# Transformer layer with sigmoid attention, gated recurrent mixer, output gates and feed-forward

A Trainium2 kernel in Tile, and a series of changes to it. Each change is traced through the code, then its result is given.

The kernel runs one layer over 1024 tokens of width 1024, with activations held in [128, 1024] tiles of tag `"s"` (40 slots) and [128, 512] tiles of tag `"h"` (10 slots). Most fp32 matmul operands are split into a high part copied by ScalarE and a low part subtracted by VectorE, and `three` sums three TensorE products in PSUM. Weights pass through the `raw`, `whi` and `wlo` tags of `wts`, two slots each, while a `Stream` of fill jobs is stepped between attention and recurrence blocks. Tile makes the semaphores and gives out the slots, and the NoSync edges of `after`, `in_turn` and `open_block` add an issue order. The gates and the feed-forward use seven-product block schemes, and a last RMS scaling in `finish_tokens` writes `OUT`.

## The inputs

The reference program's inputs, by name, type and shape:

~~~text
x: float32 [1, 1024, 1024]
norm1_g: float32 [1, 1024]
w_in: float32 [1, 1024, 5632]
b_gate: float32 [1, 2048]
lb_logits: float32 [2, 512]
hg_norm_g: float32 [1, 512]
w_o_sb: float32 [1, 512, 1024]
w_o_hg: float32 [1, 512, 1024]
w_out: float32 [1, 1024, 1024]
norm2_g: float32 [1, 1024]
w_ff1: float32 [1, 1024, 4096]
w_ff2: float32 [1, 4096, 1024]
final_g: float32 [1024]
~~~

## The kernel

This version passes the check below. Parts that the changes do not touch are left out, as marked.

~~~python
from collections import deque
from contextlib import ExitStack
import concourse.bass as bass
import concourse.tile as tile
from concourse import mybir
from concourse._compat import with_exitstack
from concourse.masks import make_identity
F32 = mybir.dt.float32
F32R = mybir.dt.float32r
I32 = mybir.dt.int32
U8 = mybir.dt.uint8
AF = mybir.ActivationFunctionType
ALU = mybir.AluOpType
AX = mybir.AxisListType
PSUM = bass.MemoryType.PSUM
NOSYNC = mybir.DependencyInfo(mybir.DependencyClass.NoSync, mybir.DependencyReason.DATA)
P = 128
T = 1024
D = 1024
NT = T // P
KT = D // P
SBW = 512
HGW = 512
NHS = 8
DHS = 64
NHG = 4
FF = 4096
NG = FF // 512
EPS = 1e-6
C_Q, C_K, C_V = 0, 512, 1024
C_F, C_I, C_QH, C_GH = 1536, 2048, 2560, 3072
C_GA, C_GB = 3584, 4608
# ... lines 33 to 50 left out
):
    nc = tc.nc
    X = x[0]
    OUT = out[0]
    W_IN, W_OSB, W_OHG, W_OUT = w_in[0], w_o_sb[0], w_o_hg[0], w_out[0]
    W_F1, W_F2 = w_ff1[0], w_ff2[0]
    N_FULL, N_HALF = 40, 10
    AHEAD = 2
    cpool = ctx.enter_context(tc.tile_pool(name="consts", bufs=1))
    small = ctx.enter_context(tc.tile_pool(name="small", bufs=2))
    spool = ctx.enter_context(tc.tile_pool(name="slots", bufs=N_FULL))
    hpool = ctx.enter_context(tc.tile_pool(name="halves", bufs=N_HALF))
    wpool = ctx.enter_context(tc.tile_pool(name="wts", bufs=2))
    psum = ctx.enter_context(tc.tile_pool(name="psum", bufs=8, space=PSUM))
    def slot(name, dt=F32):
        return spool.tile([P, 1024], dt, tag="s", name=name)
    def slot_n(name, n, dt=F32):
        if n <= 512:
            return hpool.tile([P, 512], dt, tag="h", name=name)
        return slot(name, dt)
    def bank(name):
        return psum.tile([P, 512], F32, tag="p", name=name)
    class Lane:
        def __init__(self):
            self.ends = []
            self.last = None
            self.gates = ()
    lanes = {"main": Lane(), "fill": Lane()}
    cur = ["main"]
    def after(ins, earlier):
        if earlier is not None and earlier.ins is not ins.ins:
            tc.add_manual_dep(ins.ins, earlier.ins.name, NOSYNC, reason="issue order")
        return ins
    def open_block(name):
        cur[0] = name
        lane = lanes[name]
        lane.gates = (lane.last,)
        if name == "main":
            lane.ends.append(lane.last)
        else:
            ends = lanes["main"].ends
            lane.gates += tuple(ends[-AHEAD : len(ends) - AHEAD + 1])
    def pe(ins):
        lane = lanes[cur[0]]
        for g in lane.gates:
            after(ins, g)
        lane.last = ins
        return ins
    def matmul(*a, **k):
        return pe(nc.tensor.matmul(*a, **k))
    def transpose(dst, src):
        return pe(nc.tensor.transpose(dst, src, ident))
    last_load = [None]
    def load(dst, src):
        last_load[0] = after(nc.sync.dma_start(dst, src), last_load[0])
    last_lo = [None]
    turns = {"on": False, "act": None, "dve": None}
    def in_turn(engine, ins):
        if turns["on"]:
            after(ins, turns[engine])
            turns[engine] = ins
        return ins
    def act(ins):
        return in_turn("act", ins)
    def dve(ins):
        return in_turn("dve", ins)
    def hi_copy(dst, src):
        return in_turn("act", nc.scalar.copy(dst, src))
    def lo_sub(dst, src, hi):
        return in_turn(
            "dve",
            nc.vector.tensor_tensor(out=dst, in0=src, in1=hi.bitcast(F32), op=ALU.subtract),
        )
    def hi_lo(h, l, src, hi_behind=None):
        after(hi_copy(h, src), hi_behind)
        return lo_sub(l, src, h)
    def mul(out, a, b):
        return dve(nc.vector.tensor_tensor(out=out, in0=a, in1=b, op=ALU.mult))
    def halves():
        return ((i, slice(i * 512, (i + 1) * 512)) for i in range(2))
    ident = cpool.tile([P, P], F32, tag="ident", name="ident")
# ... lines 132 to 135 left out
    expo = cpool.tile([P, NT], F32, tag="expo", name="expo")
    nc.gpsimd.memset(expo, -0.5)
    xt = []
    def load_x(tb):
        xt.append(slot(f"x{tb}"))
        load(xt[tb], X[tb * P : (tb + 1) * P, :])
    NPR = 44
    prm = cpool.tile([P, NPR], F32, tag="prm", name="prm")
# ... lines 144 to 152 left out
    def load_vectors(i, j):
        prow[i] = slot_n(f"prow{i}", P)[:, 0:P]
        r0 = 0
        for src, n in vectors[i:j]:
            load(prow[i][r0 : r0 + n, :], src.rearrange("(a b) -> a b", b=P))
            r0 += n
    def turn_vectors(i, j):
        c0, n = (sum(n for _, n in v) for v in (vectors[:i], vectors[i:j]))
        pt = bank(f"ppar{i}")
        open_block("main")
        pe(nc.tensor.transpose(pt[:, :n], prow[i][0:n], ident[:n, :n]))
        nc.vector.tensor_copy(prm[:, c0 : c0 + n], pt[:, :n])
    G1, G2, BG, LB0, LB1, HGN = 0, 8, 16, 32, 36, 40
    lb = cpool.tile([P, 4], F32, tag="lb", name="lb")
    oml = cpool.tile([P, 4], F32, tag="oml", name="oml")
    lmx = small.tile([P, 4], F32, tag="lmx", name="lmx")
    le = small.tile([P, 8], F32, tag="le", name="le")
    def lower_bounds():
        nc.vector.tensor_tensor(
            out=lmx, in0=prm[:, LB0 : LB0 + 4], in1=prm[:, LB1 : LB1 + 4], op=ALU.max
        )
        for j in range(2):
# ... lines 175 to 184 left out
        nc.vector.tensor_scalar(
            out=oml, in0=lb, scalar1=-1.0, scalar2=1.0, op0=ALU.mult, op1=ALU.add
        )
    def inv_rms(ssq, n, inv, name):
        y = small.tile([P, n], F32, tag=f"rs_y{n}", name=f"{name}_y", bufs=4)
        nc.gpsimd.tensor_scalar(
            out=ssq, in0=ssq, scalar1=inv, scalar2=EPS, op0=ALU.mult, op1=ALU.add
        )
        nc.gpsimd.tensor_tensor(out=y, in0=ssq, in1=expo[:, :n], op=ALU.pow)
        return y
    last_evac = [None]
    def token_rstd(src, name, scr):
        ssq = small.tile([P, 1], F32, tag="ssq1", name=f"{name}_ss", bufs=4)
        in_turn(
            "act", after(nc.scalar.activation(scr, src, AF.Square, accum_out=ssq), last_evac[0])
        )
        return inv_rms(ssq, 1, 1.0 / D, name)
    class Acts:
        def __init__(self, name):
            self.name = name
            self.t = {}
        def make(self, half, kp):
            self.t[half, kp] = (
# ... lines 208 to 242 left out
    class Quads:
        def __init__(self):
            self.raw, self.hl, self.s1 = {}, {}, []
            self.later = deque()
# ... lines 247 to 284 left out
        def first_lo(self, n=4):
            for _ in range(n):
                self.last_lo = lo_sub(*self.later.popleft())
        def split(self, i, kp, src):
            self.hl[i, kp] = h, l = tuple(slot(f"sq{n_}{i}{kp}", F32R) for n_ in "hl")
            self.last_lo = hi_lo(h, l, src)
        def tt(self, pr, n, out, a, b, op):
# ... lines 292 to 298 left out
            )
        def sums(self, pr, n, kp):
            r = self.raw
            if pr == 0:
                self.s1.append(slot(f"sq1{kp}"))
            self.tt(pr, n, self.s1[kp], r[1, kp], r[1, kp + 2], ALU.add)
            self.tt(pr, n, r[0, kp], self.s1[kp], r[0, kp], ALU.subtract)
# ... lines 306 to 311 left out
        def sum_form(self, i, kps=range(2)):
# ... lines 313 to 320 left out
            for kp in kps:
                self.split(i, kp, src[kp])
        def form(self, i, k):
            h, l = self.hl[i, k // 2]
            c = (k % 2) * 512
            return h[:, c : c + 512], l[:, c : c + 512]
    class Unit:
        late = False
        roomy = ()
        def split_t(self):
            pass
        def __init__(self, name, pieces, wide=False):
            self.name = name
            self.pieces = pieces
            self.wide = wide
            self.raw = None
            self.hl = None
        def load(self, upto=None):
            self.raw = self.raw or []
            for i, dmas in list(enumerate(self.pieces))[len(self.raw) : upto]:
                if i in self.roomy:
                    r = slot(f"{self.name}r{i}")
                else:
                    r = wpool.tile([P, 1024], F32, tag="raw", name=f"{self.name}r{i}")
                for lo_c, n, src in dmas:
                    kt = src.shape[1]
                    dst = r.rearrange("p (k c) -> p k c", k=kt)
                    load(dst[:, :, lo_c : lo_c + n], src)
                self.raw.append(r)
        def split(self, upto=None, hi_behind=None):
            self.load(upto)
            self.hl = self.hl or []
            for i, r in list(enumerate(self.raw))[len(self.hl) : upto]:
                if self.wide:
                    h = slot(f"{self.name}h{i}", F32R)
                    l = slot(f"{self.name}l{i}", F32R)
                else:
                    h = wpool.tile([P, 1024], F32R, tag="whi", name=f"{self.name}h{i}")
                    l = wpool.tile([P, 1024], F32R, tag="wlo", name=f"{self.name}l{i}")
                after(hi_lo(h, l, r, hi_behind), last_lo[0])
                self.hl.append((h, l))
    def cols_unit(name, parts):
        dmas, c = [], 0
        for mat, c0, n in parts:
# ... lines 365 to 367 left out
    class Stream:
        def __init__(self):
            self.jobs = []
            self.pos = 0
            self.gen = None
        def add(self, units, body):
            self.jobs.append((units, body))
            return len(self.jobs)
        def _start(self):
            units, body = self.jobs[self.pos]
            for u in units:
                u.split()
            if self.pos > 0 and not units[-1].late and not self.late_next():
                self.prefetch()
            self.gen = body()
        def late_next(self):
            return any(u.late for us, _ in self.jobs[self.pos + 1 : self.pos + 2] for u in us)
        def prefetch(self):
            nxt = []
            for us, _ in self.jobs[self.pos + 1 :]:
                nxt += [u for u in us if u.hl is None]
                if len(nxt) >= 2:
                    break
            if nxt:
                nxt[0].split(hi_behind=lanes["fill"].last)
                nxt[0].split_t()
            if len(nxt) > 1:
                nxt[1].load()
        def step(self):
            if self.gen is None:
                if self.pos >= len(self.jobs):
                    return False
                self._start()
            open_block("fill")
            if next(self.gen, StopIteration) is StopIteration:
                self.gen = None
                self.pos += 1
            return True
        def advance(self, n, upto):
            for _ in range(n):
                if self.pos >= upto or not self.step():
                    return
        def finish(self, upto):
            while self.pos < upto:
                if not self.step():
                    return
    st = Stream()
    def three(ps, wh, wl, xh, xl, first, last, goes_on=False):
        matmul(ps, wh, xh, start=first, stop=False, skip_group_check=goes_on)
        matmul(ps, wh, xl, start=False, stop=False, skip_group_check=goes_on)
        matmul(ps, wl, xh, start=False, stop=last, skip_group_check=goes_on)
    def proj_half(ps, hl, mov, nk, half, wcol=lambda k: k * P, ts=slice(0, 512)):
        wh, wl = hl
        for kt in range(nk):
# ... lines 422 to 436 left out
    def token_steps(name, unit, acts, tbs, epilogue):
        for tb in tbs:
# ... lines 439 to 447 left out
            yield
    def wide_unit(name, mat, c0):
        return Unit(
            name,
# ... lines 452 to 465 left out
    xn = Acts("xn")
    def norm1(tbs):
        for tb in tbs:
            t = xt[tb]
            r = token_rstd(t, f"n1_{tb}", slot(f"n1scr{tb}"))
            in_turn(
                "dve",
                nc.vector.tensor_scalar(out=t, in0=t, scalar1=r, scalar2=None, op0=ALU.mult),
            )
    vt, qk, osb = {}, {}, {}
    def v_epilogue(quad):
        def ep(ps, tb):
            if tb % 2 == 0:
                vt[quad, tb // 2] = slot(f"V{quad}_{tb // 2}", F32R)
            V = vt[quad, tb // 2].rearrange("p (t h s d) -> p t h s d", t=2, h=4, s=2)
# ... lines 481 to 486 left out
    def qk_epilogue(h):
        def ep(ps, half):
            if half == 0:
                qk[h] = tuple(slot(f"{n}{h}", F32R) for n in ("QH", "QL", "KS"))
            QH, QL, KS = qk[h]
# ... lines 492 to 532 left out
    QB_ORDER = (7, 0, 6, 1, 5, 2, 4, 3)
# ... lines 534 to 536 left out
    def scores(h, qb):
        open_block("main")
        nk = (qb + 1) * P
        QH, QL, KS = qk[h]
        bt, rm = slot_n(f"bt{h}_{qb}", nk), slot_n(f"rm{h}_{qb}", nk)
        for s0 in range(0, nk, 512):
            m = min(nk - s0, 512)
            n = max(m, 256)
            z = bank(f"z{h}_{qb}_{s0}")
            for i, Q in enumerate((QH, QL)):
                matmul(
                    z[:, :n],
                    Q[:, qb * P : (qb + 1) * P],
                    KS[:, s0 : s0 + n],
                    start=i == 0,
                    stop=i == 1,
                )
            c0, e = int(s0 == 0), m - (s0 + m == nk)
            nc.scalar.activation(
                rm[:, s0 + c0 - 1 : s0 + m - 1], z[:, c0:m], AF.Sigmoid, scale=-0.125
            )
            nc.scalar.activation(bt[:, s0 : s0 + e], z[:, :e], AF.Sigmoid, scale=0.125)
        lastsel[0] = nc.gpsimd.memset(bt[:, nk - 1 : nk], 0.0)
        zs[h, qb] = (bt, rm)
    bits = cpool.tile([P, 1024], U8, tag="bits", name="bits")
    nc.gpsimd.memset(bits, 0)
    nc.vector.tensor_copy(bits[:, 1024 - P - 1 : 1023], ident)
    def weights(h, qb):
# ... lines 565 to 568 left out
        for i, (a, b) in enumerate(parts):
# ... lines 570 to 580 left out
            mul(bt[:, a:b], bt[:, a:b], rm[:, a:b])
    def turn(h, qb, between):
        open_block("main")
        bt, rm = zs.pop((h, qb))
# ... lines 585 to 667 left out
    def i_job(h):
        unit = wide_unit(f"wi{h}", W_IN, C_I + h * P)
        def ep(ps, tb):
            for j in range(2):
                if tb == 0:
                    hg[h + j, "v"] = slot(f"v{h + j}")
                nc.scalar.copy(hg[h + j, "v"][:, tb * P : (tb + 1) * P], ps[:, j * P : (j + 1) * P])
        return st.add([unit], lambda: token_steps(f"pji{h}", unit, xn, range(NT), ep))
    def silu_epilogue(h, key):
        def ep(ps, half):
            t = hg_slot(h, key, half)
            nc.scalar.activation(t, ps, AF.Sigmoid)
            mul(t, ps, t)
        return ep
    j_hg = {}
    def hg_jobs(h):
        for key, c0, ep in (
            ("f", C_F, f_epilogue(h)),
            ("q", C_QH, silu_epilogue(h, "q")),
        ):
            u = cols_unit(f"w{key}{h}", [(W_IN, c0 + h * P, P)])
            j_hg[h] = proj_jobs([(f"pj{key}{h}", u, ep)], xn)
        if h % 2 == 0:
            j_hg[h] = i_job(h)
    hg_jobs(0)
    ones = cpool.tile([P, P], F32R, tag="ones", name="ones")
    nc.gpsimd.memset(ones.bitcast(F32), 1.0)
    masks = []
    def make_masks():
        mscr = slot_n("mscr", 4 * P, I32)
        m_x, m_s, m_gt, m_odd = (mscr[:, i * P : (i + 1) * P] for i in range(4))
        nc.gpsimd.iota(m_x, pattern=[[1, P]], base=0, channel_multiplier=0)
        nc.gpsimd.iota(m_s, pattern=[[0, P]], base=0, channel_multiplier=1)
        nc.vector.tensor_tensor(out=m_gt, in0=m_x, in1=m_s, op=ALU.is_gt)
# ... lines 702 to 722 left out
    LEVEL_SHARE = (4, 4.5, 4.5, 3.2, 3.2, 3.2, 2.6, 2.6)
    TAIL_SHARE = (1.5, 2.5, 2, 2, 1.5, 1.5)
    def hg_levels(h):
        dec, k, q = (hg[h, n] for n in ("pp", "k", "q"))
        sc = hg[h, "sc"] = slot(f"sc{h}")
        def scores_of(name):
            open_block("main")
            banks = []
            for half in range(2):
                S = bank(f"{name}_{half}")
# ... lines 733 to 743 left out
        def sums_of(pairs):
# ... lines 745 to 747 left out
            for c0 in range(0, n, 512):
                S = bank(f"{name}_{c0}")
# ... lines 750 to 765 left out
        for l in range(7):
            H = 1 << l
# ... lines 768 to 784 left out
            else:
                open_block("main")
                S = bank(f"sl{h}_{l}")
# ... lines 788 to 821 left out
    def hg_tail(h):
        dec, k, q, v, sc = (hg.pop((h, n)) for n in ("pp", "k", "q", "v", "sc"))
        o = ohg[h] = slot(f"o{h}")
        fc = small.tile([P, NT], F32, tag="fc", name=f"fc{h}")
# ... lines 826 to 860 left out
        for half in range(2):
            open_block("main")
            po = bank(f"pho{h}_{half}")
            ssq = small.tile([P, 4], F32, tag="ssq4", name=f"hss{h}_{half}")
# ... lines 865 to 888 left out
    class Split:
        def __init__(self, name):
            self.name = name
            self.t = {}
        def put(self, i, src, half_=None):
            if i not in self.t:
                self.t[i] = tuple(slot(f"{self.name}{n}{i}", F32R) for n in "hl")
            cs = slice(0, 1024) if half_ is None else slice(half_ * 512, (half_ + 1) * 512)
            h, l = self.t[i]
            hi_lo(h[:, cs], l[:, cs], src[:, cs])
# ... lines 899 to 904 left out
    scratch = ctx.enter_context(
        tc.tile_pool(name="scratch", bufs=1, space=bass.MemoryType.DRAM)
    )
    def dram(name, shape):
        return scratch.tile(shape, F32, tag=name, name=name)
    def half(name, dt=F32):
        return hpool.tile([P, 512], dt, tag="h", name=name)
    def add(out, a, b):
        return dve(nc.vector.tensor_tensor(out=out, in0=a, in1=b, op=ALU.add))
    def sub(out, a, b):
        return dve(nc.vector.tensor_tensor(out=out, in0=a, in1=b, op=ALU.subtract))
# ... lines 916 to 925 left out
    def out_weight_sums():
        b11, b12, b21, b22 = (out_block(i, j) for i in range(2) for j in range(2))
        for i, src in ((1, b11), (3, b12), (2, b22), (4, b21)):
            after(nc.gpsimd.dma_start(tw[i], src), lastsel[0])
            yield
        for i, src in ((1, b12), (3, b22), (2, tw[1]), (4, tw[2])):
            after(nc.gpsimd.dma_start(tw[i], src, accum_op=ALU.add), lastsel[0])
            yield
# ... lines 934 to 938 left out
    class RawUnit(Unit):
        late = True
        def __init__(self, name, cols):
            dmas = [[(0, P, W_IN[:, cs].rearrange("(k p) c -> p k c", p=P))] for cs in cols]
            super().__init__(name, dmas)
        def split(self, upto=None, hi_behind=None):
            if self.hl is not None:
                return
            self.load()
            ra, rb = self.raw
            h, l = (
                wpool.tile([P, 1024], F32R, tag=t, name=f"{self.name}{t}") for t in ("whi", "wlo")
            )
            hi_lo(h, l, ra, hi_behind)
            sub(rb, ra, rb)
            sub(rb[:, 512:], rb[:, 512:], rb[:, 0:512])
            self.hl = [(h, l)]
        def split_t(self):
            if len(self.hl) == 1:
                t = slot(f"{self.name}t", F32R)
                self.hl.append((t[:, 0:512], t[:, 512:]))
                hi_lo(*self.hl[1], self.raw[1][:, 512:])
    def raw_job(name, cols, pd, c11, begin=None, middle=None):
        u = RawUnit(name, cols)
        def steps_of(ps, wt, w0, half_, k0, start):
            wh, wl = u.hl[wt]
            for k in range(4):
                c = (w0 + k) * P
                xh, xl = xn.mov(k0 + k, half_)
                three(
                    ps, wh[:, c : c + P], wl[:, c : c + P], xh, xl, start and k == 0, k == 3, True
                )
                if k % 2 == 1:
                    yield
        def body():
            p1, p14 = (half(f"{n}_{name}") for n in ("p1", "p14"))
            ps, p4 = bank(f"pga{name}"), bank(f"pgq{name}")
            if begin:
                begin()
            yield from steps_of(ps, 0, 0, 0, 0, True)
            nc.scalar.copy(p1, ps)
            nc.scalar.dma_start(pd[:, 0, :], p1)
            if len(u.hl) == 1:
                u.split_t()
            st.prefetch()
            yield from steps_of(p4, 1, 0, 1, 4, True)
            add(p14, p1, p4)
            if middle:
                middle()
            nc.gpsimd.dma_start(pd[:, 1, :], p14)
            yield from steps_of(ps, 0, 4, 0, 4, False)
            c11(ps)
        return st.add([u], body)
    def gate_job(cb):
        def begin():
            if cb >= 6:
                load_g1(cb - 6)
        def middle():
            if cb == 3 or cb == KT - 1:
                whole_input(1, int(cb == KT - 1))
        def c11(ps):
            g1 = half(f"g1_{cb}")
            nc.scalar.activation(g1, ps, AF.Sigmoid, bias=gate_bias(0, cb))
            nc.scalar.dma_start(gd[cb], g1)
            if cb >= 4:
                a_sb.put(cb - 4, osb[cb - 4])
        cols = [gate_cols(w, cb) for w in range(2)]
        return raw_job(f"wga{cb}", cols, pd[cb], c11, begin, middle)
    def g_cols(h):
        return slice(C_GH + h * P, C_GH + (h + 1) * P)
    def g_job(j):
        def c11(ps):
            t = half(f"sg{j}")
            nc.scalar.activation(t, ps, AF.Sigmoid)
            mul(t, ps, t)
            nc.scalar.dma_start(hgd[j], t)
        return raw_job(f"wgg{j}", [g_cols(2 * j), g_cols(2 * j + 1)], hpd[j], c11)
# ... lines 1016 to 1020 left out
    WAIT = 6
# ... lines 1022 to 1026 left out
    def sum_forms():
        raw = whole
        def split(m, kp, src):
            forms[m, kp] = tuple(slot(f"gs{n}{m}{kp}", F32R) for n in "hl")
            hi_lo(*forms[m, kp], src)
# ... lines 1032 to 1064 left out
    def sb_job(cp):
        src = W_OSB[:, cp * 256 : (cp + 1) * 256].rearrange("(k p) c -> p k c", p=P)
        unit = Unit(f"wo0{cp}", [[(0, 256, src)]])
        def body():
            if cp == 0:
                side.append(sum_forms())
            for j in range(2):
# ... lines 1072 to 1075 left out
                for i, cs in halves():
# ... lines 1077 to 1082 left out
                    if i == 0:
                        mul(g1, ps, g1)
                        nc.gpsimd.dma_start(yd[cb][:, i, :], g1)
                    else:
                        y = half(f"ys{cb}")
                        nc.scalar.copy(y, ps)
                        nc.scalar.dma_start(yd[cb][:, i, :], y)
        return st.add([unit], body)
    j_raw, j_g = [], []
    hg_jobs(1)
    j_fill = j_hg[1]
    j_g.append(g_job(0))
    hg_jobs(2)
    j_raw += [gate_job(0), gate_job(1)]
    hg_jobs(3)
    j_g.append(g_job(1))
    j_raw += [gate_job(cb) for cb in range(len(j_raw), KT)]
    j_sb = [sb_job(cp) for cp in range(4)]
    class SumPair:
        roomy = ()
        def tile(self, tag, name, dt=F32):
            if tag in self.roomy:
                return slot(name, dt)
            return wpool.tile([P, 1024], dt, tag=tag, name=name)
        def __init__(self, name, cols):
            self.cb = name
            self.cols = cols
        def load(self):
            cb = self.cb
            self.raw = [self.tile("raw", f"wg{cb}r{i}") for i in range(2)]
            for i, s_, which in ((0, 0, 0), (0, 1, 1), (1, 1, 1)):
                load(
                    self.raw[i][:, s_ * 512 : (s_ + 1) * 512].rearrange("p (k c) -> p k c", k=4),
                    W_IN[i * 512 : (i + 1) * 512, self.cols[which]].rearrange(
                        "(k p) c -> p k c", p=P
                    ),
                )
        def sums(self):
            r0, r1 = self.raw
            s0, s1 = slice(0, 512), slice(512, 1024)
            sub(r0[:, s0], r0[:, s1], r0[:, s0])
            sub(r1[:, s0], r1[:, s1], r0[:, s0])
            sub(r0[:, s1], r1[:, s1], r0[:, s1])
        def casts(self, behind=None):
            cb = self.cb
            r0, r1 = self.raw
            s0, s1 = slice(0, 512), slice(512, 1024)
            h, l = (self.tile(t, f"{t}g{cb}", F32R) for t in ("whi", "wlo"))
            after(hi_lo(h, l, r1), behind)
            self.w = {6: (h[:, s0], l[:, s0]), 3: (h[:, s1], l[:, s1])}
            h, l = (slot(f"tg{n}{cb}", F32R) for n in "hl")
            after(hi_lo(h, l, r0), behind)
            self.w.update({5: (h[:, s0], l[:, s0]), 7: (h[:, s1], l[:, s1])})
        def split(self, behind=None):
            self.sums()
            self.casts(behind)
        def product(self, i, ps, start):
            open_block("fill")
            wh, wl = self.w[i]
            for k in range(4):
                c = k % 2 * 512
                xh, xl = (t[:, c : c + 512] for t in forms[i, k // 2])
                ws = slice(k * P, (k + 1) * P)
                three(ps, wh[:, ws], wl[:, ws], xh, xl, start and k == 0, k == 3, True)
        def x6(self):
            self.X = bank(f"gX{self.cb}")
            self.product(6, self.X, True)
            self.u2 = half(f"gu{self.cb}")
            self.u2_sum = add(self.u2, self.p[:, 0:512], self.X)
        def y5(self):
            self.Y = bank(f"gY{self.cb}")
            self.product(5, self.Y, True)
        def x7(self):
            self.product(7, self.X, False)
        def x7_sums(self):
            p1, p14 = self.p[:, 0:512], self.p[:, 512:1024]
            add(p1, p1, self.X)
            add(p14, p14, self.X)
        def y5_sum(self):
            add(self.p[:, 0:512], self.p[:, 0:512], self.Y)
        def y3(self):
            self.product(3, self.Y, False)
        def y3_sum(self):
            add(self.u2, self.u2, self.Y)
    class HgPair(SumPair):
        def __init__(self, j):
            self.j = j
            super().__init__(f"h{j}", [g_cols(2 * j + i) for i in range(2)])
        def load_sums(self):
            self.p, self.g11 = slot(f"prh{self.j}"), half(f"g11r{self.j}")
            load(self.p.rearrange("p (k t) -> p k t", k=2), hpd[self.j])
            load(self.g11, hgd[self.j])
# ... lines 1175 to 1181 left out
        def first_quarter(self):
            self.times(0, slice(0, 512), self.g11)
        def late_sigmoids(self):
            self.s = [self.sigmoid(self.p[:, c : c + 512]) for c in (0, 512)]
# ... lines 1186 to 1190 left out
        def early_times(self):
            g = self.sigmoid(self.u2)
            mul(self.u2, self.u2, g)
            self.times(1, slice(0, 512), self.u2)
        def put(self, i, half_):
            a_hg.put(2 * self.j + i, ohg[2 * self.j + i], half_)
    class GatePair(SumPair):
        def __init__(self, cb):
            super().__init__(cb, [gate_cols(w, cb) for w in range(2)])
        def load(self):
            cb = self.cb
            super().load()
            self.wo = half(f"wor{cb}")
            load(
                self.wo.rearrange("p (k c) -> p k c", k=4),
                W_OHG[:, cb * P : (cb + 1) * P].rearrange("(k p) c -> p k c", p=P),
            )
        def load_sums(self):
            cb = self.cb
            self.p, self.y = slot(f"pr{cb}"), slot(f"yr{cb}")
            for t, d in ((self.p, pd), (self.y, yd)):
                load(t.rearrange("p (k t) -> p k t", k=2), d[cb])
        def casts(self, behind=None):
            super().casts(behind)
            h, l = (half(f"wo{n}{self.cb}", F32R) for n in "hl")
            hi_lo(h, l, self.wo)
            self.hg = h, l
        def hg_product(self, i):
            open_block("fill")
            ps = bank(f"pyh{self.cb}_{i}")
            for _ in proj_half(ps, self.hg, a_hg.mov, 4, i):
                pass
            return ps
        def gate(self, t, which):
            act(nc.scalar.activation(t, t, AF.Sigmoid, bias=gate_bias(which, self.cb)))
        def x7_gates(self):
            self.gate(self.p[:, 0:512], 1)
            self.gate(self.p[:, 512:1024], 0)
# ... lines 1229 to 1235 left out
        def y3_gate(self):
            self.gate(self.u2, 1)
# ... lines 1238 to 1243 left out
        def out(self, i, y):
            kp, j = self.cb // 2, self.cb % 2
            if self.cb < 4:
# ... lines 1247 to 1250 left out
                return
            def put(m, t):
                nc.gpsimd.dma_start(fd[m][kp - 2][:, j, :], t)
            a, b = gp[self.cb - 4].y, self.y
            a11, a21, a12, a22 = (t[:, c : c + 512] for t in (a, b) for c in (0, 512))
            if i == 1:
# ... lines 1257 to 1264 left out
                else:
                    out_operands(m=["2"], last=a11)
                put("1", s1)
            else:
                put("b", a12)
                s4 = self.p[:, 512:1024]
                add(s4, a12, a11)
                put("4", s4)
    gp = [GatePair(cb) for cb in range(KT)]
    summed = [HgPair(0), HgPair(1)] + [gp[4 * i + j] for j in range(4) for i in range(2)]
    def gates():
        h0, h1, v0, v1 = summed[:4]
        turns.update(on=True, act=None, dve=None)
        h1.load_sums()
        h1.roomy, v0.roomy = ("whi", "wlo"), ("raw",)
        h1.sums()
        h0.first_quarter()
        h1.casts()
        v0.load()
        v1.load()
        v0.load_sums()
        h1.first_quarter()
        v0.sums()
        h0.x6()
        h0.put(0, 0)
        h1.put(0, 0)
        v0.casts()
        h0.y5()
        h0.y5_sum()
        v1.sums()
        h0.x7()
        h0.x7_sums()
        h0.late_sigmoids()
        h1.x6()
        h0.late_times()
        h0.y3()
        h0.y3_sum()
        h0.put(1, 1)
        h0.put(0, 1)
        h1.y5()
        h1.y5_sum()
        h0.early_times()
        h1.x7()
        h1.x7_sums()
        h1.late_sigmoids()
        h0.put(1, 0)
        v0.x6()
        h1.late_times()
        v1.load_sums()
        v1.casts()
        h1.y3()
        h1.y3_sum()
        v0.y5()
        v0.y5_sum()
        h1.put(1, 1)
        h1.early_times()
        v0.x7()
        v0.x7_sums()
        v0.x7_gates()
        h1.put(0, 1)
        h1.put(1, 0)
        v0.y3()
        turns["on"] = False
        summed[4].load()
        v1.x6()
        v0.y3_sum()
        v0.y3_gate()
        v0.late_half()
        v0.early_half()
        for v, n, m in zip(summed[3:], summed[4:] + [None], summed[5:] + [None] * 2):
            if v is not v1:
                v.x6()
            v.y5()
            if n:
                n.split(v.u2_sum)
                n.load_sums()
                if m:
                    m.load()
            else:
                out_form["11"].split()
                out_operands(["2"])
            v.x7()
            v.y5_sum()
            v.x7_sums()
            v.x7_gates()
# ... lines 1350 to 1355 left out
    hn = Quads()
    hsrc, hd, rms, scaled = {}, {}, {}, {}
    g2b = [None]
    def norm2_sums(tb, parts=1):
        hsrc[tb] = slot(f"hn{tb}")
        n = D // parts
        sums = []
        for i in range(parts):
            cs = slice(i * n, (i + 1) * n)
            ssq = small.tile([P, 1], F32, tag="ssq1", name=f"n2_{tb}_ss{i}", bufs=4)
            act(nc.scalar.activation(hsrc[tb][:, cs], hres[tb][:, cs], AF.Square, accum_out=ssq))
            sums.append(ssq)
        for ssq in sums[1:]:
            nc.gpsimd.tensor_tensor(out=sums[0], in0=sums[0], in1=ssq, op=ALU.add)
        rms[tb] = inv_rms(sums[0], 1, 1.0 / D, f"n2_{tb}")
    def norm2_scale(tb, parts=1):
        n = D // parts
        for i in range(parts):
            cs = slice(i * n, (i + 1) * n)
            if tb < 4:
                scaled[tb] = act(
                    nc.scalar.activation(
                        hsrc[tb][:, cs], hres[tb][:, cs], AF.Identity, scale=rms[tb]
                    )
                )
                continue
            scaled[tb] = dve(
                nc.vector.scalar_tensor_tensor(
                    out=hsrc[tb][:, cs], in0=hres[tb][:, cs], scalar=rms[tb], in1=g2b[0][:, cs],
                    op0=ALU.mult, op1=ALU.mult,
                )
            )
    def leave_h(tb, behind=None):
        hd[tb] = dram(f"hd{tb}", [P, D])
        after(nc.gpsimd.dma_start(hd[tb], hres[tb]), behind)
# ... lines 1391 to 1395 left out
    def out_load(n):
        src = tw[int(n)] if len(n) == 1 else out_block(int(n[0]) - 1, int(n[1]) - 1)
        out_form[n] = out_unit(n, src)
        out_form[n].load()
    def out_operands(w=(), m=(), last=None):
        for n in w:
            if n not in out_form:
                out_load(n)
            out_form[n].split()
        for n in m:
            merged_load(n, last)
            merged_split(n, last)
    def merged_load(n, last=None):
        merged[n] = []
        for kp in range(2):
# ... lines 1411 to 1414 left out
            else:
                load(r[:, 0:512], fd[n][kp][:, 0, :])
    def merged_split(n, last=None):
        for kp, (r, h, l) in enumerate(merged[n]):
            if kp == 0 or last is None:
# ... lines 1420 to 1435 left out
    def out_start():
# ... lines 1437 to 1442 left out
        for tb in range(4):
            W = bank(f"pwW{tb}")
# ... lines 1445 to 1497 left out
    NPAIR, NCH = FF // 256, FF // 512
# ... lines 1499 to 1502 left out
    class UpPair:
        w = None
        def __init__(self, j):
            self.j = j
        def load(self):
            self.raw = []
            for i in range(2):
                if self.j < 3:
                    r = slot(f"w1_{self.j}r{i}")
                else:
                    r = wpool.tile([P, 1024], F32, tag="raw", name=f"w1_{self.j}r{i}")
                r = r.rearrange("p (k c) -> p k c", k=4)
                src = W_F1[i * 512 : (i + 1) * 512, self.j * 256 : (self.j + 1) * 256]
                load(r, src.rearrange("(k p) c -> p k c", p=P))
                self.raw.append(r)
# ... lines 1518 to 1529 left out
        def split(self):
            if self.w is None:
                self.split_first()
            j = self.j
            r1 = self.raw[1]
            d_h, d_l = (
                wpool.tile([P, 1024], F32R, tag=t, name=f"{t}u{j}").rearrange(
                    "p (k c) -> p k c", k=4
                )
                for t in ("whi", "wlo")
            )
            hi_lo(d_h, d_l, r1)
            self.w[2] = d_h[:, :, 0:P], d_l[:, :, 0:P]
            self.w[3] = d_h[:, :, P:], d_l[:, :, P:]
        def sums(self):
            r0, r1 = self.raw
            b11, b12, b21, b22 = (r[:, :, c : c + P] for r in (r0, r1) for c in (0, P))
            for out, a, b in ((b11, b12, b11), (b12, b22, b12), (b22, b22, b11), (b21, b21, b22)):
                sub(out, a, b)
# ... lines 1549 to 1559 left out
        def sum_split(self, i):
            self.sum_hi(i)
            self.sum_lo(i)
        def product(self, i, ps, start, stop=False):
            open_block("fill")
            wh, wl = self.w[i]
            for k in range(4):
                xh, xl = hn.form(i, k)
                three(ps, wh[:, k], wl[:, k], xh, xl, start and k == 0, k == 3, True)
        def put(self, m, t, n=1):
            dst = ad[self.j // 2][:, m - 1 : m - 1 + n, self.j % 2, :]
            nc.sync.dma_start(dst, t.rearrange("p (m t) -> p m t", m=n))
# ... lines 1572 to 1581 left out
        def x6(self):
            self.X = bank(f"pX{self.j}")
            self.product(6, self.X, True)
            self.u2 = half(f"u2_{self.j}")
            add(self.u2, self.p1, self.X)
        def y5(self):
            self.Y = bank(f"pY{self.j}")
            self.product(5, self.Y, True)
        def x7(self):
            self.product(7, self.X, False)
            self.a22 = half(f"a22_{self.j}")
            add(self.a22, self.p1, self.X)
            add(self.a22, self.a22, self.Y)
            relu_square(self.a22, self.a22)
            self.put(4, self.a22)
# ... lines 1597 to 1607 left out
        def y3(self):
            self.product(3, self.Y, False, True)
            add(self.u2, self.u2, self.Y)
            relu_square(self.u2, self.u2)
# ... lines 1612 to 1661 left out
    GROUPS = (
# ... lines 1663 to 1667 left out
    LANDS = {
# ... lines 1669 to 1676 left out
    gfb = [None]
    fin = {}
    def half_ssq(tb, n):
        ssq = small.tile([P, 1], F32, tag=f"fss{n}", name=f"fss{tb}_{n}", bufs=8)
        scr = half(f"fsc{tb}_{n}")
        nc.scalar.activation(
            scr, hres[tb][:, n * 512 : (n + 1) * 512], AF.Square, accum_out=ssq
        )
        fin[tb, n] = ssq
        if n == 0:
            nc.gpsimd.tensor_scalar(
                out=ssq, in0=ssq, scalar1=1.0 / D, scalar2=EPS, op0=ALU.mult, op1=ALU.add
            )
        else:
            nc.gpsimd.tensor_scalar(
                out=ssq, in0=ssq, scalar1=1.0 / D, scalar2=fin[tb, 0], op0=ALU.mult, op1=ALU.add
            )
    def finish_tokens(tb, earlier=None):
        r = small.tile([P, 1], F32, tag="rs_y1", name=f"fr{tb}", bufs=4)
        nc.gpsimd.tensor_tensor(out=r, in0=fin[tb, 1], in1=expo[:, 0:1], op=ALU.pow)
        y = slot(f"y{tb}")
        for n, cs in halves():
            if tb >= 4 and n == 0:
                nc.scalar.mul(y[:, cs], hres[tb][:, cs], r)
            else:
                after(
                    nc.vector.scalar_tensor_tensor(
                        out=y[:, cs], in0=hres[tb][:, cs], scalar=r, in1=gfb[0][:, cs],
                        op0=ALU.mult, op1=ALU.mult,
                    ),
                    earlier,
                )
            q = nc.gpsimd if tb < 4 else nc.scalar if tb == NT - 1 and n == 0 else nc.sync
            q.dma_start(OUT[rows(tb), cs], y[:, cs])
    def two_rows(t):
        return t.rearrange("p (k c) -> p k c", k=2)
    steps = [(gi, c) for gi in range(len(GROUPS)) for c in range(NCH)]
    NST = len(steps)
    din, ops, pmb = {}, {}, {}
    def down_load(i):
# ... lines 1717 to 1720 left out
        for m, b0, b1, _ in GROUPS[gi]:
            for q in (b0, b1):
                if q is None or q in raw:
                    continue
                if not raw:
                    t = wpool.tile([P, 1024], F32, tag="raw", name=f"w2_{i}{q}")
# ... lines 1727 to 1737 left out
    def down_split(i):
        if i >= NST:
            return
        gi, c = steps[i]
        s_, raw = din.pop(i)
        ops[i] = []
        for n_, (m, b0, b1, sign) in enumerate(GROUPS[gi]):
            tag = f"{m}_{c}"
            src = raw[b0]
            if b1 is not None:
                src = raw["12" if m == 3 else b1]
                (add if sign > 0 else sub)(src, raw[b0], raw[b1])
            if n_ == 0 and i < NST - 1:
                th, tl = (
                    two_rows(wpool.tile([P, 1024], F32R, tag=n, name=f"{n}d{tag}"))
                    for n in ("whi", "wlo")
                )
            else:
                th, tl = (two_rows(slot(f"t{n}{tag}", F32R)) for n in "hl")
            hi_lo(th, tl, src)
            sh, sl = (two_rows(slot(f"s{n}{tag}", F32R)) for n in "hl")
            hi_lo(sh, sl, s_[m])
            ops[i].append((m, sh, sl, th, tl))
    def down_products(c, tb, m, sh, sl, th, tl):
# ... lines 1762 to 1814 left out
    u_qk0.load()
    u_v0.roomy = (1,)
    u_v0.load(1)
    load_x(2)
    u_v0.load()
    for tb in range(3, NT):
        load_x(tb)
    load_vectors(1, 6)
    turns["on"] = True
    norm1((0, 1))
    turn_vectors(0, 1)
    u_qk0.split()
    norm_transpose(xn, 0, 0, 2)
    st.advance(4, 1)
    u_v0.split()
    norm1((2, 3))
    st.advance(3, 1)
    norm_transpose(xn, 0, 2, 2)
    st.advance(5, 1)
    norm1(range(4, NT))
    st.advance(4, 1)
    norm_transpose(xn, 1, 0, 4)
    turns["on"] = False
    turn_vectors(1, 6)
    lower_bounds()
    st.advance(11, j_qk[0])
    scores(*items[0])
    weights(*items[0])
    st.advance(1, j_qk[0])
    scores(*items[1])
    st.finish(j_qk[0])
    n_fill = 126
    n_first = 3
    ready = deque()
    wsums = out_weight_sums()
    done = 0
    for i, it in enumerate(items):
        if i + 1 < len(items):
            weights(*items[i + 1])
        if i + 2 < len(items):
            st.finish(j_qk[items[min(i + 4, len(items) - 1)][0]])
            scores(*items[i + 2])
# ... lines 1857 to 1861 left out
        before = ready.popleft() if ready else None
        def between():
            if before:
                values(*before)
# ... lines 1866 to 1874 left out
    STEPS = (28, 42, 40, 38, 19)
# ... lines 1876 to 1990 left out
_INS = [
# ... lines 1992 to 1994 left out
_OUTS = [((1, 1024, 1024), "float32")]
def kernel(**inputs):
# ... lines 1997 to 2003 left out
    for name in _INS:
        a = _np.ascontiguousarray(inputs[name])
        arrays[f"in_{name}_dram"] = a
        args.append(
            nc.dram_tensor(
# ... lines 2009 to 2011 left out
    for i, (shape, dtype) in enumerate(_OUTS):
        dt = _mybir.dt.from_np(_np.dtype(dtype))
        args.append(nc.dram_tensor(f"out_{i}_dram", shape, dt, kind="ExternalOutput").ap())
# ... lines 2015 to 2020 left out
~~~

## The check

Each version is built for the chip and then run in the instruction-level simulator with its race detector on. The run must end, and the outputs must be finite and agree with the reference within bounds. A version can fail by a data race (a PSUM bank conflict among them), a semaphore race, a deadlock, NaN or inf, wrong values, a read of memory that it has not written, or a refusal by the build. The simulator fills memory that was never written with NaN and refuses most reads of bytes that still belong to an earlier tile. Tile gives a tile its slot at its first write; tiles of one tag take their slots in the order in which the code first writes them, while other ready work may be reordered; a deadlock over slots is found when the kernel is built.

## Change 1, to the kernel above

~~~diff
--- before.py
+++ after.py
@@ -192,13 +192,21 @@
         )
         nc.gpsimd.tensor_tensor(out=y, in0=ssq, in1=expo[:, :n], op=ALU.pow)
         return y
+    ROOT = D**-0.5
+    def plus(engine, mean, more):
+        engine.tensor_scalar(out=mean, in0=mean, scalar1=more, scalar2=None, op0=ALU.add)
+    def inv_root(engine, mean, more, name):
+        y = small.tile([P, 1], F32, tag="rs_y1", name=f"{name}_y", bufs=4)
+        plus(engine, mean, more)
+        nc.gpsimd.tensor_tensor(out=y, in0=mean, in1=expo[:, 0:1], op=ALU.pow)
+        return y
     last_evac = [None]
     def token_rstd(src, name, scr):
         ssq = small.tile([P, 1], F32, tag="ssq1", name=f"{name}_ss", bufs=4)
         in_turn(
-            "act", after(nc.scalar.activation(scr, src, AF.Square, accum_out=ssq), last_evac[0])
+            "act", after(nc.scalar.activation(scr, src, AF.Square, scale=ROOT, accum_out=ssq), last_evac[0])
         )
-        return inv_rms(ssq, 1, 1.0 / D, name)
+        return inv_root(nc.vector if name in ("n1_0", "n1_1") else nc.gpsimd, ssq, EPS, name)
     class Acts:
         def __init__(self, name):
             self.name = name
~~~

The change moves the 1/D factor of `token_rstd` into the `Square` activation as `scale=ROOT` and replaces `inv_rms` there by `inv_root`, which adds `EPS` on VectorE for two tokens blocks. Two things are to be checked: whether `ssq` plus `EPS` equals the mean square that `pow` expects, and whether the VectorE add, outside the `turns` chain, can always run before the `norm1` scaling that needs it.

`D` is 1024, so `ROOT` is 1/32. The Trainium skill's page "ScalarE: Activation LUTs" gives ACTIVATE as `func(scale * in + bias)`, and `accum_out` sums the results along the row. `Square` with `scale=ROOT` therefore leaves the sum of x²/1024 in `ssq`, which is the mean square. `plus` adds `EPS` to it once, and `pow` with `expo`, set to -0.5, gives the reciprocal root. `inv_rms` formed the same number by multiplying by `1.0 / D` and adding `EPS`.

For `n1_0` and `n1_1`, `plus` runs on `nc.vector` without `in_turn`, so it carries no chain edge. Its one input is `ssq`, written by a `Square` that reads `xt[tb]` and needs no later VectorE work. The `norm1` multiply reads `r`, `pow` writes `r` from `ssq`, and the add writes `ssq`. These dependencies put the add ahead of the multiply on the VectorE queue, and no edge leads back. Tags `ssq1` and `rs_y1` keep four slots each, first written in the same order, so the version is correct.

Verdict: it passes the check.

Result: the version passed the check.

## Change 2, to the kernel above

This one passes the check and is taken as given; a later change starts from it.

~~~diff
--- before.py
+++ after.py
@@ -327,7 +327,7 @@
     class Unit:
         late = False
         roomy = ()
-        def split_t(self):
+        def split_t(self, hi_behind=None):
             pass
         def __init__(self, name, pieces, wide=False):
             self.name = name
@@ -382,15 +382,15 @@
             self.gen = body()
         def late_next(self):
             return any(u.late for us, _ in self.jobs[self.pos + 1 : self.pos + 2] for u in us)
-        def prefetch(self):
+        def prefetch(self, behind=None):
             nxt = []
             for us, _ in self.jobs[self.pos + 1 :]:
                 nxt += [u for u in us if u.hl is None]
                 if len(nxt) >= 2:
                     break
             if nxt:
-                nxt[0].split(hi_behind=lanes["fill"].last)
-                nxt[0].split_t()
+                nxt[0].split(hi_behind=behind or lanes["fill"].last)
+                nxt[0].split_t(behind)
             if len(nxt) > 1:
                 nxt[1].load()
         def step(self):
@@ -680,13 +680,16 @@
             mul(t, ps, t)
         return ep
     j_hg = {}
-    def hg_jobs(h):
+    def hg_jobs(h, between=None):
         for key, c0, ep in (
             ("f", C_F, f_epilogue(h)),
             ("q", C_QH, silu_epilogue(h, "q")),
         ):
             u = cols_unit(f"w{key}{h}", [(W_IN, c0 + h * P, P)])
             j_hg[h] = proj_jobs([(f"pj{key}{h}", u, ep)], xn)
+            if between:
+                between()
+                between = None
         if h % 2 == 0:
             j_hg[h] = i_job(h)
     hg_jobs(0)
@@ -953,7 +956,7 @@
             sub(rb, ra, rb)
             sub(rb[:, 512:], rb[:, 512:], rb[:, 0:512])
             self.hl = [(h, l)]
-        def split_t(self):
+        def split_t(self, hi_behind=None):
             if len(self.hl) == 1:
                 t = slot(f"{self.name}t", F32R)
                 self.hl.append((t[:, 0:512], t[:, 512:]))
@@ -1123,19 +1126,25 @@
             sub(r0[:, s0], r0[:, s1], r0[:, s0])
             sub(r1[:, s0], r1[:, s1], r0[:, s0])
             sub(r0[:, s1], r1[:, s1], r0[:, s1])
-        def casts(self, behind=None):
+        def casts_hi(self):
             cb = self.cb
             r0, r1 = self.raw
             s0, s1 = slice(0, 512), slice(512, 1024)
             h, l = (self.tile(t, f"{t}g{cb}", F32R) for t in ("whi", "wlo"))
-            after(hi_lo(h, l, r1), behind)
+            self.lows = [(l, r1, h)]
             self.w = {6: (h[:, s0], l[:, s0]), 3: (h[:, s1], l[:, s1])}
             h, l = (slot(f"tg{n}{cb}", F32R) for n in "hl")
-            after(hi_lo(h, l, r0), behind)
+            self.lows.append((l, r0, h))
             self.w.update({5: (h[:, s0], l[:, s0]), 7: (h[:, s1], l[:, s1])})
+            for _, r, h in self.lows:
+                hi_copy(h, r)
+        def casts_lo(self, n, behind=None):
+            for _ in range(n):
+                after(lo_sub(*self.lows.pop(0)), behind)
         def split(self, behind=None):
             self.sums()
-            self.casts(behind)
+            self.casts_hi()
+            self.casts_lo(len(self.lows), behind)
         def product(self, i, ps, start):
             open_block("fill")
             wh, wl = self.w[i]
@@ -1210,11 +1219,11 @@
             self.p, self.y = slot(f"pr{cb}"), slot(f"yr{cb}")
             for t, d in ((self.p, pd), (self.y, yd)):
                 load(t.rearrange("p (k t) -> p k t", k=2), d[cb])
-        def casts(self, behind=None):
-            super().casts(behind)
-            h, l = (half(f"wo{n}{self.cb}", F32R) for n in "hl")
-            hi_lo(h, l, self.wo)
-            self.hg = h, l
+        def casts_hi(self):
+            super().casts_hi()
+            h, l = self.hg = tuple(half(f"wo{n}{self.cb}", F32R) for n in "hl")
+            hi_copy(h, self.wo)
+            self.lows.append((l, self.wo, h))
         def hg_product(self, i):
             open_block("fill")
             ps = bank(f"pyh{self.cb}_{i}")
@@ -1273,22 +1282,24 @@
     gp = [GatePair(cb) for cb in range(KT)]
     summed = [HgPair(0), HgPair(1)] + [gp[4 * i + j] for j in range(4) for i in range(2)]
     def gates():
-        h0, h1, v0, v1 = summed[:4]
+        h0, h1, v0, v1, v2, v3 = summed[:6]
         turns.update(on=True, act=None, dve=None)
+        h1.roomy, v0.roomy = ("whi", "wlo"), ("raw",)
         h1.load_sums()
-        h1.roomy, v0.roomy = ("whi", "wlo"), ("raw",)
         h1.sums()
         h0.first_quarter()
-        h1.casts()
+        h1.casts_hi()
+        h1.casts_lo(2)
         v0.load()
         v1.load()
         v0.load_sums()
         h1.first_quarter()
+        h0.put(0, 0)
+        h1.put(0, 0)
         v0.sums()
         h0.x6()
-        h0.put(0, 0)
-        h1.put(0, 0)
-        v0.casts()
+        v0.casts_hi()
+        v0.casts_lo(3)
         h0.y5()
         h0.y5_sum()
         v1.sums()
@@ -1304,39 +1315,46 @@
         h1.y5()
         h1.y5_sum()
         h0.early_times()
+        v1.casts_hi()
         h1.x7()
         h1.x7_sums()
+        h0.put(1, 0)
         h1.late_sigmoids()
-        h0.put(1, 0)
+        v1.casts_lo(1)
         v0.x6()
+        v1.casts_lo(2)
+        v1.load_sums()
+        v0.y5()
+        v0.y5_sum()
         h1.late_times()
-        v1.load_sums()
-        v1.casts()
         h1.y3()
         h1.y3_sum()
-        v0.y5()
-        v0.y5_sum()
         h1.put(1, 1)
+        h1.put(0, 1)
         h1.early_times()
         v0.x7()
         v0.x7_sums()
+        h1.put(1, 0)
         v0.x7_gates()
-        h1.put(0, 1)
-        h1.put(1, 0)
         v0.y3()
-        turns["on"] = False
-        summed[4].load()
+        v2.load()
         v1.x6()
         v0.y3_sum()
         v0.y3_gate()
         v0.late_half()
+        v2.sums()
         v0.early_half()
+        v2.casts_hi()
+        turns["on"] = False
         for v, n, m in zip(summed[3:], summed[4:] + [None], summed[5:] + [None] * 2):
             if v is not v1:
                 v.x6()
             v.y5()
+            if n is v2:
+                v2.casts_lo(3, v.u2_sum)
+            elif n:
+                n.split(v.u2_sum)
             if n:
-                n.split(v.u2_sum)
                 n.load_sums()
                 if m:
                     m.load()
~~~

## Change 3, on top of change 2

This one passes the check and is taken as given; later changes start from it.

~~~diff
--- before.py
+++ after.py
@@ -192,13 +192,21 @@
         )
         nc.gpsimd.tensor_tensor(out=y, in0=ssq, in1=expo[:, :n], op=ALU.pow)
         return y
+    ROOT = D**-0.5
+    def plus(engine, mean, more):
+        engine.tensor_scalar(out=mean, in0=mean, scalar1=more, scalar2=None, op0=ALU.add)
+    def inv_root(engine, mean, more, name):
+        y = small.tile([P, 1], F32, tag="rs_y1", name=f"{name}_y", bufs=4)
+        plus(engine, mean, more)
+        nc.gpsimd.tensor_tensor(out=y, in0=mean, in1=expo[:, 0:1], op=ALU.pow)
+        return y
     last_evac = [None]
     def token_rstd(src, name, scr):
         ssq = small.tile([P, 1], F32, tag="ssq1", name=f"{name}_ss", bufs=4)
         in_turn(
-            "act", after(nc.scalar.activation(scr, src, AF.Square, accum_out=ssq), last_evac[0])
+            "act", after(nc.scalar.activation(scr, src, AF.Square, scale=ROOT, accum_out=ssq), last_evac[0])
         )
-        return inv_rms(ssq, 1, 1.0 / D, name)
+        return inv_root(nc.vector if name in ("n1_0", "n1_1") else nc.gpsimd, ssq, EPS, name)
     class Acts:
         def __init__(self, name):
             self.name = name
@@ -960,7 +968,7 @@
             if len(self.hl) == 1:
                 t = slot(f"{self.name}t", F32R)
                 self.hl.append((t[:, 0:512], t[:, 512:]))
-                hi_lo(*self.hl[1], self.raw[1][:, 512:])
+                hi_lo(*self.hl[1], self.raw[1][:, 512:], hi_behind)
     def raw_job(name, cols, pd, c11, begin=None, middle=None):
         u = RawUnit(name, cols)
         def steps_of(ps, wt, w0, half_, k0, start):
@@ -979,11 +987,11 @@
             if begin:
                 begin()
             yield from steps_of(ps, 0, 0, 0, 0, True)
-            nc.scalar.copy(p1, ps)
+            copied = nc.scalar.copy(p1, ps)
             nc.scalar.dma_start(pd[:, 0, :], p1)
             if len(u.hl) == 1:
                 u.split_t()
-            st.prefetch()
+            st.prefetch(copied)
             yield from steps_of(p4, 1, 0, 1, 4, True)
             add(p14, p1, p4)
             if middle:
@@ -1094,8 +1102,7 @@
     j_raw, j_g = [], []
     hg_jobs(1)
     j_fill = j_hg[1]
-    j_g.append(g_job(0))
-    hg_jobs(2)
+    hg_jobs(2, lambda: j_g.append(g_job(0)))
     j_raw += [gate_job(0), gate_job(1)]
     hg_jobs(3)
     j_g.append(g_job(1))
@@ -1381,11 +1388,17 @@
         for i in range(parts):
             cs = slice(i * n, (i + 1) * n)
             ssq = small.tile([P, 1], F32, tag="ssq1", name=f"n2_{tb}_ss{i}", bufs=4)
-            act(nc.scalar.activation(hsrc[tb][:, cs], hres[tb][:, cs], AF.Square, accum_out=ssq))
+            act(
+                nc.scalar.activation(
+                    hsrc[tb][:, cs], hres[tb][:, cs], AF.Square, scale=ROOT, accum_out=ssq
+                )
+            )
             sums.append(ssq)
-        for ssq in sums[1:]:
-            nc.gpsimd.tensor_tensor(out=sums[0], in0=sums[0], in1=ssq, op=ALU.add)
-        rms[tb] = inv_rms(sums[0], 1, 1.0 / D, f"n2_{tb}")
+        if parts == 1:
+            rms[tb] = inv_root(nc.gpsimd, sums[0], EPS, f"n2_{tb}")
+        else:
+            plus(nc.gpsimd, sums[0], EPS)
+            rms[tb] = inv_root(nc.gpsimd, sums[1], sums[0], f"n2_{tb}")
     def norm2_scale(tb, parts=1):
         n = D // parts
         for i in range(parts):
@@ -1698,20 +1711,13 @@
         ssq = small.tile([P, 1], F32, tag=f"fss{n}", name=f"fss{tb}_{n}", bufs=8)
         scr = half(f"fsc{tb}_{n}")
         nc.scalar.activation(
-            scr, hres[tb][:, n * 512 : (n + 1) * 512], AF.Square, accum_out=ssq
+            scr, hres[tb][:, n * 512 : (n + 1) * 512], AF.Square, scale=ROOT, accum_out=ssq
         )
         fin[tb, n] = ssq
         if n == 0:
-            nc.gpsimd.tensor_scalar(
-                out=ssq, in0=ssq, scalar1=1.0 / D, scalar2=EPS, op0=ALU.mult, op1=ALU.add
-            )
-        else:
-            nc.gpsimd.tensor_scalar(
-                out=ssq, in0=ssq, scalar1=1.0 / D, scalar2=fin[tb, 0], op0=ALU.mult, op1=ALU.add
-            )
+            plus(nc.gpsimd, ssq, EPS)
     def finish_tokens(tb, earlier=None):
-        r = small.tile([P, 1], F32, tag="rs_y1", name=f"fr{tb}", bufs=4)
-        nc.gpsimd.tensor_tensor(out=r, in0=fin[tb, 1], in1=expo[:, 0:1], op=ALU.pow)
+        r = inv_root(nc.vector if tb >= 4 else nc.gpsimd, fin[tb, 1], fin[tb, 0], f"fr{tb}")
         y = slot(f"y{tb}")
         for n, cs in halves():
             if tb >= 4 and n == 0:
@@ -1765,7 +1771,7 @@
             if b1 is not None:
                 src = raw["12" if m == 3 else b1]
                 (add if sign > 0 else sub)(src, raw[b0], raw[b1])
-            if n_ == 0 and i < NST - 1:
+            if n_ == 0 and i < NST - 2:
                 th, tl = (
                     two_rows(wpool.tile([P, 1024], F32R, tag=n, name=f"{n}d{tag}"))
                     for n in ("whi", "wlo")
~~~

## Change 4, on top of change 3

~~~diff
--- before.py
+++ after.py
@@ -161,7 +161,7 @@
         pt = bank(f"ppar{i}")
         open_block("main")
         pe(nc.tensor.transpose(pt[:, :n], prow[i][0:n], ident[:n, :n]))
-        nc.vector.tensor_copy(prm[:, c0 : c0 + n], pt[:, :n])
+        dve(nc.vector.tensor_copy(prm[:, c0 : c0 + n], pt[:, :n]))
     G1, G2, BG, LB0, LB1, HGN = 0, 8, 16, 32, 36, 40
     lb = cpool.tile([P, 4], F32, tag="lb", name="lb")
     oml = cpool.tile([P, 4], F32, tag="oml", name="oml")
@@ -1357,11 +1357,8 @@
             if v is not v1:
                 v.x6()
             v.y5()
-            if n is v2:
-                v2.casts_lo(3, v.u2_sum)
-            elif n:
+            if n:
                 n.split(v.u2_sum)
-            if n:
                 n.load_sums()
                 if m:
                     m.load()
@@ -1388,17 +1385,11 @@
         for i in range(parts):
             cs = slice(i * n, (i + 1) * n)
             ssq = small.tile([P, 1], F32, tag="ssq1", name=f"n2_{tb}_ss{i}", bufs=4)
-            act(
-                nc.scalar.activation(
-                    hsrc[tb][:, cs], hres[tb][:, cs], AF.Square, scale=ROOT, accum_out=ssq
-                )
-            )
+            act(nc.scalar.activation(hsrc[tb][:, cs], hres[tb][:, cs], AF.Square, accum_out=ssq))
             sums.append(ssq)
-        if parts == 1:
-            rms[tb] = inv_root(nc.gpsimd, sums[0], EPS, f"n2_{tb}")
-        else:
-            plus(nc.gpsimd, sums[0], EPS)
-            rms[tb] = inv_root(nc.gpsimd, sums[1], sums[0], f"n2_{tb}")
+        for ssq in sums[1:]:
+            nc.gpsimd.tensor_tensor(out=sums[0], in0=sums[0], in1=ssq, op=ALU.add)
+        rms[tb] = inv_rms(sums[0], 1, 1.0 / D, f"n2_{tb}")
     def norm2_scale(tb, parts=1):
         n = D // parts
         for i in range(parts):
@@ -1711,7 +1702,7 @@
         ssq = small.tile([P, 1], F32, tag=f"fss{n}", name=f"fss{tb}_{n}", bufs=8)
         scr = half(f"fsc{tb}_{n}")
         nc.scalar.activation(
-            scr, hres[tb][:, n * 512 : (n + 1) * 512], AF.Square, scale=ROOT, accum_out=ssq
+            scr, hres[tb][:, n * 512 : (n + 1) * 512], AF.Square, accum_out=ssq
         )
         fin[tb, n] = ssq
         if n == 0:
@@ -1845,8 +1836,9 @@
         load_x(tb)
     load_vectors(1, 6)
     turns["on"] = True
-    norm1((0, 1))
+    norm1((0,))
     turn_vectors(0, 1)
+    norm1((1,))
     u_qk0.split()
     norm_transpose(xn, 0, 0, 2)
     st.advance(4, 1)
~~~

The change drops the separate `v2` branch in the `gates` loop, restores unscaled squares in `norm2_sums` and `half_ssq`, and moves `turn_vectors(0, 1)` between two `norm1` calls. Two things are to be checked: whether `v2`'s raw tiles pass through `sums` and `casts_hi` exactly once, and whether the value `finish_tokens` raises to the power -0.5 is the mean square plus `EPS`.

`v2` is `summed[4]`, and `v2.sums()` and `v2.casts_hi()` still stand before the loop. In the first pass `v` is `v1` and `n` is `v2`, so `n.split(v.u2_sum)` calls `sums` and `casts_hi` again on the same raws, with no load between. `sums` works in place: the first call leaves b12 - b11 and b22 - b12 in `r0`, and the second turns them into b22 - 2·b12 + b11 and b12. The weights of products 5, 6 and 7 of `v2` are wrong. This fault is met first, but it only alters numbers and stops nothing.

In `half_ssq`, `Square` now has no scale, so each `ssq` is a plain sum over 512 columns. `plus(nc.gpsimd, ssq, EPS)` adds `EPS` alone, and `inv_root` in `finish_tokens` adds `fin[tb, 0]` to `fin[tb, 1]` before `pow`. No line on this path divides by `D`. The value is 1024 times the mean square, `r` is 32 times too small, and both halves of every `y` carry that factor. Every element of `OUT` is scaled to one thirty-second, far outside the bound.

Verdict: it gives wrong values.

Result: the version gave wrong values.

~~~text
output 0 (1, 1024, 1024): relative error 9.694e-01 (under 2e-2 is asked for); farthest at (0, 504, 787): 0.15642064809799194 for 5.096887588500977
~~~

## Change 5, on top of change 3

~~~diff
--- before.py
+++ after.py
@@ -1711,13 +1711,20 @@
         ssq = small.tile([P, 1], F32, tag=f"fss{n}", name=f"fss{tb}_{n}", bufs=8)
         scr = half(f"fsc{tb}_{n}")
         nc.scalar.activation(
-            scr, hres[tb][:, n * 512 : (n + 1) * 512], AF.Square, scale=ROOT, accum_out=ssq
+            scr, hres[tb][:, n * 512 : (n + 1) * 512], AF.Square, accum_out=ssq
         )
         fin[tb, n] = ssq
         if n == 0:
-            plus(nc.gpsimd, ssq, EPS)
+            nc.gpsimd.tensor_scalar(
+                out=ssq, in0=ssq, scalar1=1.0 / D, scalar2=EPS, op0=ALU.mult, op1=ALU.add
+            )
+        else:
+            nc.gpsimd.tensor_scalar(
+                out=ssq, in0=ssq, scalar1=1.0 / D, scalar2=fin[tb, 0], op0=ALU.mult, op1=ALU.add
+            )
     def finish_tokens(tb, earlier=None):
-        r = inv_root(nc.vector if tb >= 4 else nc.gpsimd, fin[tb, 1], fin[tb, 0], f"fr{tb}")
+        r = small.tile([P, 1], F32, tag="rs_y1", name=f"fr{tb}", bufs=4)
+        nc.gpsimd.tensor_tensor(out=r, in0=fin[tb, 1], in1=expo[:, 0:1], op=ALU.pow)
         y = slot(f"y{tb}")
         for n, cs in halves():
             if tb >= 4 and n == 0:
@@ -1771,7 +1778,7 @@
             if b1 is not None:
                 src = raw["12" if m == 3 else b1]
                 (add if sign > 0 else sub)(src, raw[b0], raw[b1])
-            if n_ == 0 and i < NST - 2:
+            if n_ == 0 and i < NST - 1:
                 th, tl = (
                     two_rows(wpool.tile([P, 1024], F32R, tag=n, name=f"{n}d{tag}"))
                     for n in ("whi", "wlo")
~~~

The change restores the final norm's unscaled squares, GpSimd 1/D scaling and direct `pow`, and lets the penultimate `down_split` step use `wpool` tiles again. Two things are to be checked: whether `fin[tb, 1]` holds the mean square plus `EPS`, each factor applied once, when `finish_tokens` reads it, and whether that step's `whi` and `wlo` tiles get slots whose release does not wait on later work.

`Square` has no scale here, so `ssq` of each half is a plain sum over 512 columns. For `n == 0` GpSimd multiplies by `1.0 / D` and adds `EPS`; for `n == 1` it multiplies by `1.0 / D` and adds `fin[tb, 0]`. `fin[tb, 1]` is then the sum over 1024 columns divided by 1024, plus one `EPS`. `finish_tokens` raises that tile directly with `expo[:, 0:1]`, with no further add. Tile orders each step by its read of the tile before it, and `fss0` and `fss1` have eight buffers for eight token blocks, so no slot is reused.

In `down_split` only `n_ == 0` takes `wpool` tiles, one `whi` and one `wlo` per step. With two slots of each, step i waits for the operands of step i - 2, so step `NST - 2` waits for those of `NST - 4`, which only that earlier step's own `hi_lo` and products read. It is one more turn of the alternation that steps up to `NST - 3` already make. Step `NST - 1` asks `slot` instead, and the penultimate step now takes two fewer `"s"` tiles. Both places hold.

Verdict: it passes the check.

Result: the version passed the check.
